# A change to a kernel

A Trainium2 kernel in Tile. Each change is traced through the code before it is run; then its result is given, and at the end why.

## The inputs

From the reference program:

~~~python
D_MODEL = 1024
BATCH = 1
SEQ = 256
DEPTH = 4
N_MIXERS = 3
N_GDN = (DEPTH + 2) // 3
N_SB = (DEPTH + 1) // 3
N_DSA = DEPTH // 3
D_FF = 2816
NORM_EPS = 1e-6
ROPE_THETA = 500000.0
Q_BLOCK = 128
GDN_HEADS = 8
GDN_HEAD_DIM = 128
GDN_DIM = GDN_HEADS * GDN_HEAD_DIM
GDN_CONV = 4
GDN_CHUNK = 64
GDN_IN = 4 * GDN_DIM + 2 * GDN_HEADS
SB_HEADS = 8
SB_HEAD_DIM = 128
SB_DIM = SB_HEADS * SB_HEAD_DIM
DSA_HEADS = 8
DSA_Q_RANK = 384
DSA_KV_RANK = 256
DSA_ROPE_DIM = 32
DSA_NOPE_DIM = 96
DSA_QK_DIM = DSA_ROPE_DIM + DSA_NOPE_DIM
DSA_V_DIM = 128
DSA_IDX_HEADS = 8
DSA_IDX_DIM = 64
DSA_TOPK_MAX = 256
DSA_IN = DSA_Q_RANK + DSA_KV_RANK + DSA_ROPE_DIM + DSA_IDX_DIM + DSA_IDX_HEADS
DEPTH_2 = 2
GRID_W = 64
CTX_LEN = 256
HEAD_DIM = 64
NA_HEADS = D_MODEL // 2 // HEAD_DIM
NA_WIN_ROWS = 8
NA_WIN_COLS = 16
DIFF_HEAD_DIM = 64
DIFF_V_DIM = 2 * DIFF_HEAD_DIM
DIFF_HEADS = D_MODEL // 2 // DIFF_V_DIM
NA_WIDTH = NA_HEADS * HEAD_DIM
DIFF_V_WIDTH = DIFF_HEADS * DIFF_V_DIM
def setup_inputs(seed=0):
    out = dict(first_inputs(seed))
    for name, value in second_inputs(seed + 1).items():
        if name != "x":
            out[name + "_2"] = value
    return out
def setup_inputs(seed=0):
    import zlib
    import numpy as np
    out = dict(_drawn_inputs(seed))
    spreads = {}
    factors = {'dsa_ckv_norm': 7.393, 'na_rpb_2': 5.021}
    for name, (base, spread) in spreads.items():
        noise = np.random.default_rng([zlib.crc32(name.encode()), seed]).standard_normal(out[name].shape)
        drawn = base * np.exp(spread * noise) if base else spread * noise
        out[name] = jnp.asarray(drawn.astype(out[name].dtype))
    for name, factor in factors.items():
        out[name] = (out[name] * factor).astype(out[name].dtype)
    return out
~~~

## The kernel

This version passes the check below. Parts that the changes do not touch are left out, as marked.

~~~python
import math
from contextlib import ExitStack
import numpy as np
import concourse.bass as bass
import concourse.tile as tile
from concourse import mybir
F32 = mybir.dt.float32
F32R = mybir.dt.float32r
BF16 = mybir.dt.bfloat16
I32 = mybir.dt.int32
U8 = mybir.dt.uint8
AF = mybir.ActivationFunctionType
ALU = mybir.AluOpType
AX = mybir.AxisListType
PSUM = bass.MemoryType.PSUM
DRAM = bass.MemoryType.DRAM
P = 128
D = 1024
FF = 2816
NF = FF // 256
# ... lines 21 to 25 left out
class Net:
    def __init__(self, tc, es, a):
        self.tc, self.nc, self.a = tc, tc.nc, a
        pool = lambda name, **k: es.enter_context(tc.tile_pool(name=name, bufs=1, **k))
        self.cp = pool("const")
        self.wp = pool("weights")
        self.sp = pool("work")
        self.pp = pool("psum", space=PSUM)
        self.dp = pool("dram", space=DRAM)
        nc = self.nc
        self.x = [self.cp.tile([P, D], F32, tag=f"x{m}", name=f"x{m}") for m in range(2)]
        self.ident = self.cp.tile([P, P], F32, tag="ident", name="ident")
        self.ones = self.cp.tile([P, P], F32, tag="ones", name="ones")
        nc.sync.dma_start(self.ident, a["c_ident"])
        nc.gpsimd.memset(self.ones, 1.0)
    def ps(self, tag, name=None):
        return self.pp.tile([P, 512], F32, tag=tag, name=name or tag, bufs=4 if tag == "acc" else 2)
    def t1(self, name, dt=F32):
        return self.sp.tile([P, 256], dt, tag="t1", name=name, bufs=6)
    def t2(self, name, dt=F32):
        return self.sp.tile([P, 512], dt, tag="t2", name=name, bufs=6)
    def m8(self, name, dt=F32):
        return self.sp.tile([P, 2048], dt, tag="m8", name=name, bufs=8)
    def small(self, name, n=16, dt=F32, bufs=2):
        if n <= 32:
            return self.sp.tile([P, 32], dt, tag="sm", name=name, bufs=40)[:, :n]
        return self.sp.tile([P, n], dt, tag=name, name=name, bufs=bufs)
    def cst(self, name):
        return self.sp.tile([P, 512], F32, tag="cst", name=name, bufs=1)
    def bcast(self, row, name):
        t = self.sp.tile([P, D], F32, tag="bc", name=name, bufs=4)
        self.nc.sync.dma_start(t, row.partition_broadcast(P))
        return t
    def rsqrt(self, y, v, name="rsq"):
        nc = self.nc.vector
        n = v.shape[1]
        t = self.small(name + "t", 16)[:, :n]
        h = self.small(name + "h", 16)[:, :n]
# ... lines 64 to 71 stand in the diff
        sq = self.sp.tile([P, D], BF16, tag="t2", name="sq", bufs=6)
        st = self.small(f"st{m}", 4)
        nc.scalar.activation(sq, x, AF.Square, accum_out=st[:, 0:1])
        nc.vector.tensor_scalar(st[:, 1:2], st[:, 0:1], 1.0 / D, EPS, op0=ALU.mult, op1=ALU.add)
        self.rsqrt(st[:, 2:3], st[:, 1:2], f"rs{m}")
        return st[:, 2:3]
    def split(self, hi, lo, src):
        self.nc.scalar.copy(hi, src)
        self.nc.vector.tensor_sub(lo, src, hi.bitcast(F32))
    def to_feature(self, src, hi, lo, k0, m):
        p = self.ps("tr")
        for k in range(4):
            self.nc.tensor.transpose(p[:, k * P:(k + 1) * P], src[:, k * P:(k + 1) * P], self.ident)
        ms = slice(m * P, (m + 1) * P)
        self.split(hi[:, k0:k0 + 4, ms], lo[:, k0:k0 + 4, ms], p.rearrange("p (k t) -> p k t", k=4))
    def xtiles(self):
        return (self.sp.tile([P, 8, 256], F32R, tag="xTh", name="xTh", bufs=1),
                self.sp.tile([P, 8, 256], F32R, tag="xTl", name="xTl", bufs=1))
    def norm(self, x, g, shift=None, defer=False, out=None):
# ... lines 91 to 93 left out
        for m in range(2):
            if not defer:
                rs.append(self.rstd(x[m], m))
            for n in range(2):
                sl = slice(n * 512, (n + 1) * 512)
# ... lines 99 to 111 left out
        raw = self.wp.tile([P, 2048], F32, tag="wraw", name="wraw", bufs=3)
        hi = self.wp.tile([P, 2048], F32R, tag="whi", name="whi", bufs=3)
# ... lines 114 to 119 left out
        mm = self.nc.tensor.matmul
        (ah, al), (bh, bl) = lhs, rhs
        mm(p, ah, bh, start=start, stop=False)
        mm(p, ah, bl, start=False, stop=False)
        mm(p, al, bh, start=False, stop=stop)
    def load_k(self, src, nk, cw, kpg):
        out = []
        for k0 in range(0, nk, kpg):
            kn = min(kpg, nk - k0)
            h, l = self.weights(src(k0, kn), kn, cw)
            out += [(h[:, k], l[:, k]) for k in range(kn)]
        return out
    def proj(self, x, src, nk, cw, evac, kpg=4, tag="acc", tiles=range(2)):
# ... lines 133 to 140 left out
    def proj_t(self, x, src, nk, cw, evac, kpg=4, tag="acc", sub=P):
        w = self.load_k(src, nk, cw, kpg)
        xh, xl = x
        for c in range(0, cw // sub):
            if c % 2 == 0:
                bank = self.ps(tag)
            p = bank[:sub, (c % 2) * 256:(c % 2 + 1) * 256]
            for k in range(nk):
                h, l = w[k]
                cs = slice(c * sub, (c + 1) * sub)
                self.mm3t(p, (h[:, cs], l[:, cs]), (xh[:, k, :], xl[:, k, :]), k == 0, k == nk - 1)
            evac(c, p)
    def mm3t(self, p, w, x, start, stop):
        mm = self.nc.tensor.matmul
        (wh, wl), (xh, xl) = w, x
        mm(p, wh, xh, start=start, stop=False)
        mm(p, wh, xl, start=False, stop=False)
        mm(p, wl, xh, start=False, stop=stop)
    def add_out(self, x, w_out, oh, ol, gate=None):
        nc = self.nc
        for n in range(2):
            sl = slice(n * 512, (n + 1) * 512)
            def evac(m, p):
                if gate is not None:
                    t = self.t2("og")
                    nc.vector.tensor_mul(t, p, gate[:, sl])
                    nc.vector.tensor_add(x[m][:, sl], t, x[m][:, sl])
                else:
                    nc.vector.tensor_add(x[m][:, sl], p, x[m][:, sl])
# ... lines 170 to 172 left out
        for kg in range(2):
# ... lines 174 to 181 left out
        p = self.ps("gu")
# ... lines 183 to 191 left out
    def ffn(self, x, wgu, wd, g, shift=None, gate=None):
        nc, mm = self.nc, self.nc.tensor.matmul
        defer = shift is None
        xh, xl, rs = self.norm(x, g, shift, defer)
        def gate_up(f):
            w = self.gu_weights(wgu, f)
            pt = self.ps("tr")
            for m in range(2):
                h = self.hidden((xh, xl), w, m, rs[m] if defer else None)
                for j in range(2):
                    o = j * 256 + m * P
                    nc.tensor.transpose(pt[:, o:o + P], h[:, j * P:(j + 1) * P], self.ident)
            hh, hl = self.t2("hh", F32R), self.t2("hl", F32R)
            self.split(hh, hl, pt)
            return hh, hl
        acc = [[self.ps("acc") for n in range(2)] for m in range(2)]
        def down(f, hT):
            hh, hl = hT
            h, l = self.weights(wd[f], 2, 1024)
            for m in range(2):
                for n in range(2):
                    ns = slice(n * 512, (n + 1) * 512)
                    for k in range(2):
                        ms = slice(k * 256 + m * P, k * 256 + (m + 1) * P)
                        self.mm3(acc[m][n], (hh[:, ms], hl[:, ms]), (h[:, k, ns], l[:, k, ns]),
                                 f == 0 and k == 0, f == NF - 1 and k == 1)
# ... lines 218 to 223 stand in the diff
        down(NF - 1, prev)
        for m in range(2):
            for n in range(2):
                sl = slice(n * 512, (n + 1) * 512)
                if gate is None:
                    nc.vector.scalar_tensor_tensor(x[m][:, sl], acc[m][n], 0.5, x[m][:, sl], op0=ALU.mult, op1=ALU.add)
                else:
                    t = self.t2("fg")
                    nc.vector.scalar_tensor_tensor(t, acc[m][n], 0.5, gate[:, sl], op0=ALU.mult, op1=ALU.mult)
                    nc.vector.tensor_add(x[m][:, sl], t, x[m][:, sl])
    def gdn(self, j, g):
        nc, mm, a = self.nc, self.nc.tensor.matmul, self.a
        v_ = nc.vector
        H = 8
        w_in = a["gdn_w_zba"][j]
        x = self.norm(self.x, g)[:2]
        cst = self.cst("gdn_cst")
        nc.gpsimd.dma_start(cst[:, :2 * P], a["c_gdn"])
        utri, madd, ng, cw = cst[:, :P], cst[:, P:2 * P], cst[:, 2 * P:3 * P], cst[:, 3 * P:3 * P + 96]
        msk = self.sp.tile([P, 6 * P], U8, tag="msk", name="gdn_msk", bufs=1)
        mf = self.m8("mskf")[:, :6 * P]
        nc.gpsimd.dma_start(mf, a["c_gdn_mask"])
        nc.gpsimd.tensor_copy(msk, mf)
        nc.gpsimd.dma_start(cw, a["gdn_conv"][j])
        cw = cw.rearrange("p (t w) -> p t w", w=4)
        par = self.small("gpar", 16, bufs=1)
        nc.gpsimd.dma_start(par[:, 0:8], a["gdn_dt_bias"][j].partition_broadcast(P))
        nc.gpsimd.dma_start(par[:, 8:16], a["gdn_a_log"][j].partition_broadcast(P))
# ... lines 252 to 258 stand in the diff
                    nc.scalar.activation(sz[:, m, c0:1024], p[:, :330], AF.Silu)
# ... lines 260 to 268 stand in the diff
        hb = lambda c: c[:, None, :].to_broadcast([P, 2, H])
        b, t = col("g_b"), col("g_t")
        v_.tensor_copy(two(b), ba[:, :, 0:8])
        v_.tensor_add(two(t), ba[:, :, 8:16], hb(par[:, 0:8]))
        nea = self.small("g_ea", 8)
        nc.scalar.activation(nea, par[:, 8:16], AF.Exp)
        ab, e = self.small("g_ab", 32), self.small("g_e", 32)
        v_.scalar_tensor_tensor(ab[:, :16], b, -1.0, b, op0=ALU.mult, op1=ALU.max)
        v_.scalar_tensor_tensor(ab[:, 16:], t, -1.0, t, op0=ALU.mult, op1=ALU.max)
        nc.scalar.activation(e, ab, AF.Exp, scale=-1.0)
        beta, d = col("g_beta"), col("g_d")
        v_.tensor_scalar(d, e[:, :16], 1.0, None, op0=ALU.add)
# ... lines 281 to 285 left out
        v_.tensor_scalar(s, ea, 2.0, None, op0=ALU.add)
# ... lines 287 to 292 left out
        v_.scalar_tensor_tensor(q, q, 1.0, s, op0=ALU.add, op1=ALU.mult)
        v_.tensor_scalar(t, t, 0.0, None, op0=ALU.max)
        v_.scalar_tensor_tensor(t, q, 2.0, t, op0=ALU.mult, op1=ALU.add)
        gg = col("g_g")
        v_.scalar_tensor_tensor(two(gg), two(t), -1.0, hb(nea), op0=ALU.mult, op1=ALU.mult)
        p = self.ps("tr")
# ... lines 299 to 304 left out
        for h in range(H):
            if h % 4 == 0:
                dec.append(self.m8("dec")[:, :1536].rearrange("p (h i) -> p h i", h=4))
            if h % 2 == 0:
                p = self.ps("tr")
            for m in range(2):
                o = (h % 2) * 256 + m * P
                c = m * 8 + h
                mm(p[:, o:o + P], gg[:, c:c + 1].to_broadcast([P, P]), utri, start=True, stop=True)
            if h % 2 == 1:
                tm = self.t2("tm")
                v_.tensor_add(tm.rearrange("p (q i) -> p q i", q=4), p.rearrange("p (q i) -> p q i", q=4),
                              madd[:, None, :].to_broadcast([P, 4, P]))
                for hh in (h - 1, h):
                    o = (hh % 2) * 256
                    dh = dec[-1][:, hh % 4]
                    nc.scalar.activation(dh[:, :P], tm[:, o:o + P], AF.Exp, bias=ngl[:, hh:hh + 1])
# ... lines 322 to 369 stand in the diff
            for c in range(4):
                dh = dec[hg][:, c]
                p = self.ps("acc")
                mm(p, qk[:, c, 0, :P], qk[:, c].rearrange("p c t -> p (c t)"), start=True, stop=True)
                v_.scalar_tensor_tensor(ua0[hg][:, c], p.rearrange("p (c i) -> p c i", c=2), nb[:, c:c + 1],
                                        dh[:, None, :256].to_broadcast([P, 2, 256]), op0=ALU.mult, op1=ALU.mult)
                if c % 2 == 0:
                    p1 = self.ps("acc")
                pp = p1[:, (c % 2) * 256:(c % 2 + 1) * 256].rearrange("p (c i) -> p c i", c=2)
# ... lines 379 to 450 stand in the diff
                mm(hp(p, h), ua0[hg][:, h % 4, 0, P:], hp(w0, h), start=True, stop=True)
            r1 = self.t2("r1")
# ... lines 453 to 459 stand in the diff
                for h in hn:
                    mm(hp(p, h), ua0[hg][:, h % 4, 1, m * P:(m + 1) * P], hp(w0, h), start=True, stop=m == 0)
                    if m:
                        mm(hp(p, h), ua1[:, h, 1, :], hp(w1, h), start=False, stop=True)
                v_.tensor_tensor(o[:, m, sl].rearrange("p (h d) -> p h d", h=4), p.rearrange("p (h d) -> p h d", h=4),
                                 nsq[:, m * 8 + hg * 4:m * 8 + hg * 4 + 4, None].to_broadcast([P, 4, P]), op=ALU.mult)
        oh, ol = self.xtiles()
        for m in range(2):
            sq = self.sp.tile([P, D], F32, tag="bc", name="osq", bufs=4)
            nc.gpsimd.tensor_tensor(sq, o[:, m], o[:, m], op=ALU.mult)
            ss, rr = self.small("o_ss", 8), self.small("o_r", 8)
            ov = o[:, m].rearrange("p (h d) -> p h d", h=H)
            v_.tensor_reduce(ss, sq.rearrange("p (h d) -> p h d", h=H), AX.X, ALU.add)
            v_.tensor_scalar(ss, ss, 1.0 / P, EPS, op0=ALU.mult, op1=ALU.add)
            self.rsqrt(rr, ss, "ors")
            nc.gpsimd.tensor_tensor(sz[:, m], sz[:, m], o[:, m], op=ALU.mult)
            v_.tensor_tensor(ov, sz[:, m].rearrange("p (h d) -> p h d", h=H), rr[:, :, None].to_broadcast([P, H, P]), op=ALU.mult)
# ... lines 477 to 482 stand in the diff
        scale = P ** -0.5
        x = self.norm(self.x, g)[:2]
        cst = self.cst("sb_cst")
        nc.gpsimd.dma_start(cst[:, :3 * P], a["c_sb"])
        later, madd, mone = cst[:, :P], cst[:, P:2 * P], cst[:, 2 * P:3 * P]
        src = lambda c: lambda k0, kn: a["sb_w_in"][j, c, k0 // 4]
# ... lines 489 to 491 left out
        def to_sbuf(t, h0):
            def evac(c, p):
                nc.scalar.copy(t[:, h0 + c], p)
            return evac
        for n in range(2):
            self.proj_t(x, src(2 + n), 8, 512, to_sbuf(k, n * 4))
            self.proj_t(x, src(n), 8, 512, to_sbuf(q, n * 4))
        for n in range(2):
            def evac(m, p):
                v_.tensor_copy(v[:, m, n * 512:(n + 1) * 512], p)
            self.proj(x, src(4 + n), 8, 512, evac)
        oh, ol = self.xtiles()
        for h in range(8):
            z = self.ps("acc")
# ... lines 506 to 520 left out
            s = self.ps("acc")
# ... lines 522 to 526 left out
            p = self.ps("tr")[:, :256]
            hs = slice(h * P, (h + 1) * P)
# ... lines 529 to 532 left out
    def rope(self, out1, out2, x1, x2, cos, sin, shape, tmp):
        nc = self.nc
        t1, t2 = tmp
        nc.vector.tensor_mul(t1, x1, cos)
        nc.gpsimd.tensor_tensor(t2, x2, sin, op=ALU.mult)
        nc.vector.tensor_sub(out1, t1, t2)
        nc.vector.tensor_mul(t1, x2, cos)
        nc.gpsimd.tensor_tensor(t2, x1, sin, op=ALU.mult)
        nc.vector.tensor_add(out2, t1, t2)
    def transposed(self, src, n, evac, tag="tr"):
# ... lines 543 to 546 left out
    def dsa(self, j, g):
        nc, mm, a = self.nc, self.nc.tensor.matmul, self.a
        v_ = nc.vector
        H = 8
        cst = self.cst("dsa_cst")
# ... lines 552 to 556 left out
        gn = self.sp.tile([P, D], F32, tag="bc", name="dsa_g", bufs=4)
        for o, n, name in ((0, 384, "dsa_cq_norm"), (384, 256, "dsa_ckv_norm"), (640, 64, "dsa_kidx_norm")):
            nc.gpsimd.dma_start(gn[:, o:o + n], a[name][j].partition_broadcast(P))
        inv = self.small("dsa_inv", 3, bufs=1)
# ... lines 561 to 565 left out
        for c0 in (0, 372):
            def evac(m, p):
                nc.scalar.activation(pj[:, m, c0:c0 + 372], p, AF.Copy, scale=rs[m])
# ... lines 569 to 599 left out
            p = self.ps("tr")
# ... lines 601 to 604 left out
            p = self.ps("tr")
# ... lines 606 to 643 left out
                    bank = self.ps("acc")
# ... lines 645 to 662 left out
        for n in range(2):
            def evac_q(m, p):
                hs = slice(4 * n, 4 * n + 4)
# ... lines 666 to 689 left out
        scale = P ** -0.5
        for h in range(H):
            bank = self.ps("acc")
            pT = self.ps("tr")
# ... lines 694 to 702 left out
            pt = self.t2("pt")
            nc.scalar.copy(pt[:, :256], pT[:, :256])
            v_.tensor_copy(pt[:, 384:], pT[:, 384:])
            p = self.ps("acc")[:, :256]
            hs = slice(h * P, (h + 1) * P)
            mm(p, v[:, 0, hs], pt[:, :256], start=True, stop=False)
            mm(p[:, P:], v[:, 1, hs], pt[:, 384:], start=False, stop=True)
            self.split(oh[:, h], ol[:, h], p)
        return oh, ol
    def softmax(self, s, normalize=True):
        nc = self.nc
        st = self.small("smx", 4, bufs=6)
        nc.vector.tensor_reduce(st[:, 0:1], s, AX.X, ALU.max, negate=True)
        nc.scalar.activation(s, s, AF.Exp, bias=st[:, 0:1], accum_out=st[:, 1:2])
        nc.vector.reciprocal(st[:, 2:3], st[:, 1:2])
        if normalize:
            nc.vector.tensor_scalar(s, s, st[:, 2:3], None, op0=ALU.mult)
# ... lines 720 to 753 stand in the diff
        g = self.bcast(self.a["norm_g_2"][i, n], "mg")
        s = self.mod_row(i, 3 * n + 1, ctx)
        self.nc.vector.scalar_tensor_tensor(g, s, 1.0, g, op0=ALU.add, op1=ALU.mult)
        return g, self.mod_row(i, 3 * n, ctx)
    def ctx_ffn_up(self):
        nc, a = self.nc, self.a
        cx = [self.sp.tile([P, D], F32, tag="bc", name="cx", bufs=4) for m in range(2)]
        xt = (self.m8("cxh", F32R).rearrange("p (k t) -> p k t", k=8),
              self.m8("cxl", F32R).rearrange("p (k t) -> p k t", k=8))
        self.hid = self.dp.tile([NF, P, 512], F32, tag="hid", name="hid", bufs=1)
        for m in range(2):
            nc.sync.dma_start(cx[m], a["ctx_2"][m * P:(m + 1) * P])
            r = self.rstd(cx[m], m)
            nc.vector.tensor_scalar(cx[m], cx[m], r, None, op0=ALU.mult)
        gs = self.small("cgs", 24, bufs=1).rearrange("p (r k) -> p r k", r=3)
        nc.gpsimd.dma_start(gs[:, 0], a["norm_g_2"][0, 0].rearrange("(k p) -> p k", p=P))
        nc.gpsimd.dma_start(gs[:, 1], self.mod[0][1, D:2 * D].rearrange("(k p) -> p k", p=P))
        nc.gpsimd.dma_start(gs[:, 2], self.mod[0][1, 0:D].rearrange("(k p) -> p k", p=P))
        nc.vector.scalar_tensor_tensor(gs[:, 0], gs[:, 1], 1.0, gs[:, 0], op0=ALU.add, op1=ALU.mult)
        for k in range(8):
            p = self.ps("tr")[:, :256]
            for m in range(2):
                nc.tensor.transpose(p[:, m * P:(m + 1) * P], cx[m][:, k * P:(k + 1) * P], self.ident)
            t = self.t1("cxm")
            nc.vector.tensor_scalar(t, p, gs[:, 0, k:k + 1], gs[:, 2, k:k + 1], op0=ALU.mult, op1=ALU.add)
            self.split(xt[0][:, k], xt[1][:, k], t)
        return xt
    def ctx_up_chunk(self, xt, f):
        nc = self.nc
        w = self.gu_weights(self.a["ffn_gu_2"][0, 0], f)
        pt = self.ps("tr")
        for m in range(2):
            h = self.hidden(xt, w, m, None)
            for j in range(2):
                o = j * 256 + m * P
                nc.tensor.transpose(pt[:, o:o + P], h[:, j * P:(j + 1) * P], self.ident)
        t = self.t2("chid")
        nc.scalar.copy(t, pt)
        nc.gpsimd.dma_start(self.hid[f], t)
    def ctx_down(self, n):
        nc, a = self.nc, self.a
        if n == 0:
            self.cnew = self.dp.tile([256, D], F32, tag="cnew", name="cnew", bufs=1)
        sl = slice(n * 512, (n + 1) * 512)
        acc = [self.ps("gu") for m in range(2)]
        for f2 in range(0, NF, 2):
            fn = min(2, NF - f2)
            h, l = self.weights(a["ffn_down_ctx"][n, :, 2 * f2:2 * f2 + 2 * fn], 2 * fn, 512)
            for f in range(f2, f2 + fn):
                t = self.t2("chid")
                nc.gpsimd.dma_start(t, self.hid[f])
                hh, hl = self.t2("hh", F32R), self.t2("hl", F32R)
                self.split(hh, hl, t)
                for k in range(2):
                    for m in range(2):
                        ms = slice(k * 256 + m * P, k * 256 + (m + 1) * P)
                        kk = (f - f2) * 2 + k
                        self.mm3(acc[m], (hh[:, ms], hl[:, ms]), (h[:, kk], l[:, kk]),
                                 f == 0 and k == 0, f == NF - 1 and k == 1)
        gate = self.t2("cgate")
        nc.gpsimd.dma_start(gate, self.mod[0][1, 2 * D + n * 512:2 * D + (n + 1) * 512].partition_broadcast(P))
        for m in range(2):
            c = self.t2("cres")
            nc.gpsimd.dma_start(c, a["ctx_2"][m * P:(m + 1) * P, sl])
            t = self.t2("cy")
            nc.vector.scalar_tensor_tensor(t, acc[m], 0.5, gate, op0=ALU.mult, op1=ALU.mult)
            nc.vector.tensor_add(t, t, c)
            nc.gpsimd.dma_start(self.cnew[m * P:(m + 1) * P, sl], t)
    def attend(self, j):
        nc, mm, a = self.nc, self.nc.tensor.matmul, self.a
        v_ = nc.vector
# ... lines 825 to 828 left out
        ct = (self.m8("cxh", F32R).rearrange("p (k t) -> p k t", k=8),
              self.m8("cxl", F32R).rearrange("p (k t) -> p k t", k=8))
# ... lines 831 to 833 left out
        lv = self.t1("lamv")
# ... lines 835 to 843 left out
        cst = self.cst("att_cst")
# ... lines 845 to 860 left out
        src = lambda c: lambda k0, kn: a["attn_w_in_2"][j, c, k0 // 4]
# ... lines 862 to 867 left out
            def evac(m, p):
                r = self.t2("rot")
                pv = p.rearrange("p (h f c) -> p h f c", h=8, c=2)
                rv = r.rearrange("p (h f c) -> p h f c", h=8, c=2)
                c, s = (rot[:, m, None, i].to_broadcast([P, 8, 32]) for i in range(2))
                u = self.t1("rotu").rearrange("p (h f) -> p h f", h=8)
                v_.tensor_tensor(rv[:, :, :, 0], pv[:, :, :, 0], c, op=ALU.mult)
                v_.tensor_tensor(u, pv[:, :, :, 1], s, op=ALU.mult)
                nc.gpsimd.tensor_tensor(rv[:, :, :, 0], rv[:, :, :, 0], u, op=ALU.subtract)
                u = self.t1("rotu").rearrange("p (h f) -> p h f", h=8)
                v_.tensor_tensor(rv[:, :, :, 1], pv[:, :, :, 0], s, op=ALU.mult)
                v_.tensor_tensor(u, pv[:, :, :, 1], c, op=ALU.mult)
                nc.gpsimd.tensor_tensor(rv[:, :, :, 1], rv[:, :, :, 1], u, op=ALU.add)
                self.transposed(r, 4, lambda p: nc.scalar.copy(t[:, :, m * P:(m + 1) * P], p.rearrange("p (c t) -> p c t", c=4)))
# ... lines 882 to 892 left out
                            bank = self.ps("acc")
# ... lines 894 to 901 left out
                        p = self.ps("acc")
# ... lines 903 to 914 left out
        scale = 64 ** -0.5
        def weights_t(s, m, pt):
            p = self.ps("tr")
# ... lines 918 to 920 left out
        for hp in range(4):
            bank = self.ps("acc")
            for hh in range(2):
                h, o = 2 * hp + hh, 64 * hh
                pt = self.sp.tile([P, D], F32, tag="bc", name="pT", bufs=4).rearrange("p (c t) -> p c t", c=4)
                for m in range(2):
                    p = self.ps("acc")
# ... lines 928 to 942 left out
                    p = self.ps("acc")
# ... lines 944 to 953 left out
                p = self.ps("tr")
# ... lines 955 to 957 left out
                p = self.ps("acc")[:, :P]
# ... lines 959 to 961 left out
        for m in range(2):
            od = ods[m]
            ov = od.rearrange("p (h d) -> p h d", h=4)
            sq = self.t2("odsq")
            nc.gpsimd.tensor_tensor(sq, od, od, op=ALU.mult)
            ss, rr = self.small("od_ss", 4), self.small("od_r", 4)
# ... lines 968 to 974 left out
    def conv_mix(self, j, g, shift):
        nc, a = self.nc, self.a
        v_ = nc.vector
        x = self.norm(self.x, g, shift)[:2]
        cw = self.small("cmw", 24, bufs=1)
        nc.gpsimd.dma_start(cw, a["conv_w_2"][j])
        cw = cw.rearrange("p (t w) -> p t w", w=3)
        oh = self.m8("cmh", F32R).rearrange("p (k t) -> p k t", k=8)
        ol = self.m8("cml", F32R).rearrange("p (k t) -> p k t", k=8)
        src = lambda c: lambda k0, kn: a["conv_w_in_2"][j, c, k0 // 4]
        for n in range(2):
# ... lines 986 to 989 left out
            def evac_h(c, p):
                u, v, ct = cg[:, c], vv[:, c], n * 4 + c
# ... lines 992 to 1000 left out
            self.proj_t(x, src(n), 8, 512, evac_b)
        return oh, ol
    def final(self, g, out):
        nc = self.nc
        for m in range(2):
            r = self.rstd(self.x[m], m)
            for n in range(2):
                sl = slice(n * 512, (n + 1) * 512)
                t = self.t2("fin")
                nc.vector.scalar_tensor_tensor(t, self.x[m][:, sl], r, g[:, sl], op0=ALU.mult, op1=ALU.mult)
                nc.sync.dma_start(out[m * P:(m + 1) * P, sl], t)
    def run(self, out, stop=None):
        nc, a = self.nc, self.a
        for m in range(2):
# ... lines 1015 to 1023 stand in the diff
        n = 0
        def done():
            nonlocal n
            n += 1
            if n == stop:
                for m in range(2):
# ... lines 1030 to 1042 stand in the diff
            self.ffn(self.x, a["ffn2_gu"][i], a["ffn2_w_down"][i], self.bcast(a["ffn2_norm"][i], "g"))
            if done():
                return
# ... lines 1046 to 1051 left out
        for i in range(2):
            for s in range(3):
# ... lines 1054 to 1062 left out
                    q = s // 2
                    self.ffn(self.x, a["ffn_gu_2"][i, q], a["ffn_w_down_2"][i, q], *self.mod_norm(i, s),
                             gate=self.mod_row(i, 3 * s + 2))
# ... lines 1066 to 1083 stand in the diff
def _gate_up(gate, up):
    f = lambda w: w.reshape(2, 4, P, NF, 256).transpose(3, 0, 2, 1, 4)
    return np.stack([f(gate), f(up)], axis=3)
def _layout(i):
    each = lambda w, f: np.stack([f(x) for x in w])
    b512 = lambda w: each(w, lambda x: _blocks(x, 512, 4))
    down = lambda w: w.reshape(NF, 2, P, D).transpose(0, 2, 1, 3)
# ... lines 1091 to 1095 left out
    for n in ("mix_norm", "final_norm", "gdn_dt_bias", "gdn_a_log", "gdn_norm", "dsa_w_in", "dsa_cq_norm", "dsa_ckv_norm",
              "dsa_kidx_norm", "dsa_w_uq", "dsa_w_qidx", "dsa_w_uk", "dsa_w_uv", "mod_b_2", "norm_g_2", "diff_lambda_2",
# ... lines 1098 to 1116 left out
def _constants():
# ... lines 1118 to 1130 left out
    def inv(theta, r):
        return (f(theta) ** (-np.arange(r // 2, dtype=f) * f(2.0 / r))).astype(f)
    t = np.arange(256)
    rope = np.concatenate(table(t, inv(500000.0, 32)) + table(t, inv(500000.0, 16)), axis=1)
# ... lines 1135 to 1140 left out
    st = np.clip(q - 8, 0, 48)
    cm = np.where((k >= st) & (k < st + 16), 0.0, NEG)
    out["c_colmask"] = np.concatenate([cm, cm], axis=0)
    return {n: np.ascontiguousarray(v, dtype=f) for n, v in out.items()}
def build(shapes, stop=None):
    import concourse.bacc as bacc
# ... lines 1147 to 1153 stand in the diff
    from concourse.bass_utils import run_bass_kernel_spmd
    arrays = {n: np.ascontiguousarray(v) for n, v in _layout({k: np.asarray(v) for k, v in inputs.items()}).items()}
    arrays.update(_constants())
    nc = build({n: (v.shape, v.dtype) for n, v in arrays.items()})
    r = run_bass_kernel_spmd(nc, [{f"in_{n}": v for n, v in arrays.items()}], core_ids=[0])
    return r.results[0]["out_0"].reshape(1, 256, D)
~~~

## The check

Each version is built for the chip and then run in the instruction-level simulator with its race detector on. The run must end, and the outputs must be finite and agree with the reference within bounds. A version can fail by a data race, a semaphore race, a deadlock, NaN or inf, wrong values, a read of memory that it has not written, or a refusal by the build. The simulator fills memory that was never written with NaN and refuses most reads of bytes that still belong to an earlier tile. Tile gives a tile its slot at its first write; tiles of one tag take their slots in the order in which the code first writes them, while other ready work may be reordered; a deadlock over slots is found when the kernel is built.

## Change 1, to the kernel above

~~~diff
--- before.py
+++ after.py
@@ -64,8 +64,11 @@
         nc.tensor_scalar(y.bitcast(I32), v.bitcast(I32), -0.5, 1597463007.0, op0=ALU.mult, op1=ALU.add)
         nc.tensor_scalar(h, v, -0.5, None, op0=ALU.mult)
         for _ in range(3):
-            nc.tensor_mul(t, y, y)
-            nc.tensor_mul(t, t, h)
+            if n == 1:
+                nc.scalar_tensor_tensor(t, y, y, h, op0=ALU.mult, op1=ALU.mult)
+            else:
+                nc.tensor_mul(t, y, y)
+                nc.tensor_mul(t, t, h)
             nc.scalar_tensor_tensor(y, t, 1.5, y, op0=ALU.add, op1=ALU.mult)
     def rstd(self, x, m):
         nc = self.nc
@@ -218,6 +221,7 @@
         prev = None
         for f in range(NF):
             cur = gate_up(f)
+            next(self.mod_steps, None)
             if prev is not None:
                 down(f - 1, prev)
             prev = cur
@@ -252,7 +256,7 @@
         nc.gpsimd.dma_start(ng, a["gdn_norm"][j].partition_broadcast(P))
         sz = self.m8("sz").rearrange("p (m n) -> p m n", m=2)
         ba = self.small("ba", 32).rearrange("p (m n) -> p m n", m=2)
-        for c0, w in ((0, 348), (348, 346), (694, 346)):
+        def project_z(c0, w):
             def evac(m, p):
                 if c0 == 694:
                     v_.tensor_copy(ba[:, m], p[:, 330:346])
@@ -260,9 +264,7 @@
                 else:
                     nc.scalar.activation(sz[:, m, c0:c0 + w], p, AF.Silu)
             self.proj(x, lambda k0, kn: dense_2d(w_in, k0, kn, c0, w), 8, w, evac)
-        for m in range(2):
-            szv = sz[:, m].rearrange("p (h d) -> p h d", h=H)
-            nc.gpsimd.tensor_tensor(szv, szv, ng[:, None, :].to_broadcast([P, H, P]), op=ALU.mult)
+        project_z(694, 346)
         def col(name):
             return self.small(name, 16)
         two = lambda t: t.rearrange("p (m h) -> p m h", m=2)
@@ -322,48 +324,43 @@
                     nc.scalar.activation(dh[:, P:2 * P], p[:, o + P:o + 2 * P], AF.Exp, bias=ngl[:, 16 + hh:17 + hh])
                     nc.scalar.activation(dh[:, 2 * P:], tm[:, o + P:o + 2 * P], AF.Exp, bias=ngl[:, 8 + hh:9 + hh])
         vt = self.m8("vt").rearrange("p (m n) -> p m n", m=2)
-        ua0 = []
+        ua0, ST = [], []
         ua1 = self.m8("ua1").rearrange("p (h c i) -> p h c i", h=H, c=2)
-        nsq = self.small("nsq", 16)
-        for hg in range(2):
-            qk = self.m8("qk").rearrange("p (h c t) -> p h c t", h=4, c=2)
-            ss = self.ps("tr", "ss")
-            pv = None
-            vts = []
-            def conv(kind):
-                def evac(c, p):
-                    ct = kind * 8 + hg * 4 + c
-                    acc = self.t1("cacc")
-                    nc.scalar.activation(acc, p, AF.Copy, scale=cw[:, ct, 3:4])
-                    for sh in (1, 2, 3):
-                        v_.scalar_tensor_tensor(acc[:, sh:], p[:, :256 - sh], cw[:, ct, 3 - sh:4 - sh], acc[:, sh:],
-                                                op0=ALU.mult, op1=ALU.add)
-                    if kind == 2:
-                        vc = self.t1("vc")
-                        nc.scalar.activation(vc, acc, AF.Silu)
-                        for m in range(2):
-                            nc.tensor.transpose(pv[m][:, c * P:(c + 1) * P], vc[:, m * P:(m + 1) * P], self.ident)
-                        return
-                    o = qk[:, c, 1 - kind]
-                    nc.scalar.activation(o, acc, AF.Silu)
-                    sq = self.t1("sqt")
-                    nc.gpsimd.tensor_tensor(sq, o, o, op=ALU.mult)
-                    for m in range(2):
-                        cc = kind * 8 + m * 4 + c
-                        mm(ss[:, cc:cc + 1], sq[:, m * P:(m + 1) * P], self.ones[:, 0:1], start=True, stop=True)
-                return evac
-            def project(kind):
-                self.proj_t(x, lambda k0, kn: a["gdn_w_qkv"][j, kind * 2 + hg, k0 // 4], 8, 512, conv(kind))
-            project(1)
-            project(0)
+        nsq, rin = self.small("nsq", 16), self.small("g_ri", 16)
+        def conv(kind, hg, out):
+            def evac(c, p):
+                ct = kind * 8 + hg * 4 + c
+                acc = self.t1("cacc")
+                nc.scalar.activation(acc, p, AF.Copy, scale=cw[:, ct, 3:4])
+                for sh in (1, 2, 3):
+                    v_.scalar_tensor_tensor(acc[:, sh:], p[:, :256 - sh], cw[:, ct, 3 - sh:4 - sh], acc[:, sh:],
+                                            op0=ALU.mult, op1=ALU.add)
+                out(c, acc)
+            self.proj_t(x, lambda k0, kn: a["gdn_w_qkv"][j, kind * 2 + hg, k0 // 4], 8, 512, evac)
+        qks, sss = [None, None], [None, None]
+        def project_qk(kind, hg):
+            if qks[hg] is None:
+                qks[hg] = self.m8("qk").rearrange("p (h c t) -> p h c t", h=4, c=2)
+                sss[hg] = self.ps("tr", "ss")
+            qk, ss = qks[hg], sss[hg]
+            def out(c, acc):
+                o = qk[:, c, 1 - kind]
+                nc.scalar.activation(o, acc, AF.Silu)
+                sq = self.t1("sqt")
+                nc.scalar.activation(sq, o, AF.Square)
+                for m in range(2):
+                    cc = kind * 8 + m * 4 + c
+                    mm(ss[:, cc:cc + 1], sq[:, m * P:(m + 1) * P], self.ones[:, 0:1], start=True, stop=True)
+            conv(kind, hg, out)
+        def scores(hg):
+            qk, ss = qks[hg], sss[hg]
             sv, r = self.small("g_sv", 16), self.small("g_r", 16)
             v_.tensor_scalar(sv, ss[:, :16], EPS, None, op0=ALU.add)
             self.rsqrt(r, sv, "grs")
             hs = slice(hg * 4, hg * 4 + 4)
-            nb, rinv = self.small("g_nb", 8), self.small("g_ri", 8)
-            nsv = two(nsq)[:, :, hs]
-            v_.tensor_scalar(nsv, two(r[:, :8]), -(P ** -0.5), None, op0=ALU.mult)
-            v_.tensor_mul(rinv, sv[:, 8:], r[:, 8:])
+            nb = self.small("g_nb", 8)
+            v_.tensor_scalar(two(nsq)[:, :, hs], two(r[:, :8]), -(P ** -0.5), None, op0=ALU.mult)
+            v_.tensor_tensor(two(rin)[:, :, hs], two(sv[:, 8:]), two(r[:, 8:]), op=ALU.mult)
             v_.tensor_mul(nb, r[:, 8:], r[:, 8:])
             v_.scalar_tensor_tensor(two(nb), two(nb), -1.0, two(beta)[:, :, hs], op0=ALU.mult, op1=ALU.mult)
             ua0.append(self.m8("ua0").rearrange("p (h c i) -> p h c i", h=4, c=2))
@@ -379,72 +376,49 @@
                 mm(pp, qk[:, c, 0, P:], qk[:, c, :, P:], start=True, stop=True)
                 v_.scalar_tensor_tensor(ua1[:, hg * 4 + c], pp, nb[:, 4 + c:5 + c],
                                         dh[:, None, 256:].to_broadcast([P, 2, P]), op0=ALU.mult, op1=ALU.mult)
+            inv = self.gdn_inverse(hg, ua0[hg], ua1[:, hs], msk)
+            next(inv)
+            return inv
+        def project_v(hg):
             pv = [self.ps("acc", f"pv{m}") for m in range(2)]
-            project(2)
+            def out(c, acc):
+                vc = self.t1("vc")
+                nc.scalar.activation(vc, acc, AF.Silu)
+                for m in range(2):
+                    nc.tensor.transpose(pv[m][:, c * P:(c + 1) * P], vc[:, m * P:(m + 1) * P], self.ident)
+            conv(2, hg, out)
             for m in range(2):
                 v_.tensor_tensor(vt[:, m, hg * 512:(hg + 1) * 512].rearrange("p (h d) -> p h d", h=4),
                                  pv[m].rearrange("p (h d) -> p h d", h=4),
-                                 rinv[:, m * 4:m * 4 + 4, None].to_broadcast([P, 4, P]), op=ALU.mult)
-        U = lambda t, h: ua0[h // 4][:, h % 4, 0, :P] if t == 0 else ua1[:, h, 0, :]
-        su = self.dp.tile([P, 2, H, P], F32, tag="su", name="su", bufs=1)
-        for hg in range(2):
-            nc.scalar.dma_start(su[:, 0, hg * 4:hg * 4 + 4], ua0[hg][:, :, 0, :P])
-        nc.scalar.dma_start(su[:, 1], ua1[:, :, 0, :])
-        bl = self.t1("bl").rearrange("p (j i) -> p j i", j=16)
-        flat = su.rearrange("j t h i -> j (t h) i")
-        for blk in range(8):
-            nc.scalar.dma_start(bl[blk * 16:(blk + 1) * 16],
-                                flat[blk * 16:(blk + 1) * 16, :, blk * 16:(blk + 1) * 16].rearrange("j t i -> t j i"))
-        T16, S16, pr = self.t1("T16"), self.t1("S16"), self.t1("pr16")
-        T16 = T16.rearrange("p (i c) -> p i c", i=16)
-        nc.gpsimd.memset(T16, 0.0)
-        for i in range(16):
-            nc.gpsimd.memset(T16[:, i, i:i + 1], 1.0)
-        for i in range(1, 16):
-            pv_ = pr[:, :i * i].rearrange("p (c j) -> p c j", c=i)
-            v_.tensor_tensor(pv_, T16[:, 0:i, 0:i].rearrange("p j c -> p c j"),
-                             bl[:, 0:i, i:i + 1].rearrange("p j o -> p o j").to_broadcast([P, i, i]), op=ALU.mult)
-            v_.tensor_reduce(T16[:, i, 0:i], pv_, AX.X, ALU.add)
-        S16 = S16.rearrange("p (i c) -> p i c", i=16)
-        v_.tensor_copy(S16, T16.rearrange("p i c -> p c i"))
-        S = self.m8("S").rearrange("p (h i) -> p h i", h=16)
-        T = self.m8("T").rearrange("p (h i) -> p h i", h=16)
-        for full, scr, src in ((S, self.scr[0], S16), (T, self.scr[1], T16)):
-            for blk in range(8):
-                bs = slice(blk * 16, (blk + 1) * 16)
-                nc.scalar.dma_start(scr[bs, :, bs].rearrange("i t c -> t i c"), src[bs])
-            nc.scalar.dma_start(full, scr)
-        mb = msk.rearrange("p (l i) -> p l i", l=6)
-        for lv in range(3):
-            for q in range(4):
-                qs = slice(q * 4, q * 4 + 4)
-                four = lambda t: t.rearrange("p (h i) -> p h i", h=4)
-                bc = lambda c: mb[:, c:c + 1, :].to_broadcast([P, 4, P])
-                p = self.ps("acc")
-                for h in range(4):
-                    th = q * 4 + h
-                    mm(p[:, h * P:(h + 1) * P], U(th // 8, th % 8), T[:, th], start=True, stop=True)
-                x1 = self.t2("x1")
-                nc.scalar.copy(x1, p)
-                ps_ = self.ps("acc")
-                for h in range(4):
-                    mm(ps_[:, h * P:(h + 1) * P], x1[:, h * P:(h + 1) * P], S[:, q * 4 + h], start=True, stop=True)
-                if lv < 2:
-                    pt = self.ps("acc")
-                    for h in range(4):
-                        mm(pt[:, h * P:(h + 1) * P], S[:, q * 4 + h], x1[:, h * P:(h + 1) * P], start=True, stop=True)
-                    v_.copy_predicated(T[:, qs], bc(3 + lv), four(pt))
-                v_.copy_predicated(S[:, qs], bc(lv), four(ps_))
-        w = self.m8("gw").rearrange("p (m n) -> p m n", m=2)
+                                 rin[:, m * 8 + hg * 4:m * 8 + hg * 4 + 4, None].to_broadcast([P, 4, P]), op=ALU.mult)
+        project_qk(1, 0)
+        project_qk(0, 0)
+        inv0 = scores(0)
+        project_qk(1, 1)
+        next(inv0)
+        project_qk(0, 1)
+        inv1 = scores(1)
+        project_v(0)
+        ST.append(next(inv0))
+        next(inv1)
+        project_v(1)
+        ST.append(next(inv1))
+        project_z(0, 348)
+        project_z(348, 346)
+        for m in range(2):
+            szv = sz[:, m].rearrange("p (h d) -> p h d", h=H)
+            nc.gpsimd.tensor_tensor(szv, szv, ng[:, None, :].to_broadcast([P, H, P]), op=ALU.mult)
         o = self.m8("go").rearrange("p (m n) -> p m n", m=2)
         hp = lambda t, h: t[:, (h % 4) * P:(h % 4 + 1) * P]
         for hg in range(2):
             hn = range(hg * 4, hg * 4 + 4)
             sl = slice(hg * 512, (hg + 1) * 512)
-            w0, w1 = w[:, 0, sl], w[:, 1, sl]
+            w = self.sp.tile([P, D], F32, tag="bc", name="gw", bufs=4)
+            w0, w1 = w[:, :512], w[:, 512:]
+            S = ST[hg]
             p = self.ps("acc")
             for h in hn:
-                mm(hp(p, h), S[:, h], vt[:, 0, h * P:(h + 1) * P], start=True, stop=True)
+                mm(hp(p, h), S[:, 0, h % 4], vt[:, 0, h * P:(h + 1) * P], start=True, stop=True)
             nc.scalar.copy(w0, p)
             p = self.ps("acc")
             for h in hn:
@@ -453,7 +427,7 @@
             v_.tensor_add(r1, p, vt[:, 1, sl])
             p = self.ps("acc")
             for h in hn:
-                mm(hp(p, h), S[:, 8 + h], hp(r1, h), start=True, stop=True)
+                mm(hp(p, h), S[:, 1, h % 4], hp(r1, h), start=True, stop=True)
             nc.scalar.copy(w1, p)
             for m in range(2):
                 p = self.ps("acc")
@@ -477,6 +451,55 @@
             for n in range(2):
                 self.to_feature(o[:, m, n * 512:(n + 1) * 512], oh, ol, 4 * n, m)
         return oh, ol
+    def gdn_inverse(self, hg, ua0, ua1, msk):
+        nc, mm, v_ = self.nc, self.nc.tensor.matmul, self.nc.vector
+        U = lambda th: ua0[:, th % 4, 0, :P] if th < 4 else ua1[:, th % 4, 0, :]
+        scr = self.scr[hg]
+        def blocks(t):
+            return bass.AP(tensor=t.tensor, offset=t.offset, ap=[[16 * 129, 64], [P, 16], [1, 16]])
+        rows = lambda t: t[:, :P].rearrange("t j i -> j t i")
+        q = nc.gpsimd
+        q.dma_start(scr[0][0:4, :P].rearrange("t j i -> j t i"), ua0[:, :, 0, :P])
+        q.dma_start(scr[0][4:8, :P].rearrange("t j i -> j t i"), ua1[:, :, 0, :])
+        bl, T16, S16, pr = (self.t1(n)[:64].rearrange("p (i c) -> p i c", i=16) for n in ("bl", "T16", "S16", "pr16"))
+        q.dma_start(bl, blocks(scr[0]))
+        yield
+        nc.gpsimd.memset(T16, 0.0)
+        nc.gpsimd.memset(T16.rearrange("p i c -> p (i c)")[:, 0:256:17], 1.0)
+        for i in range(1, 16):
+            pv = pr.rearrange("p i c -> p (i c)")[:, :i * i].rearrange("p (c j) -> p c j", c=i)
+            v_.tensor_tensor(pv, T16[:, 0:i, 0:i].rearrange("p j c -> p c j"),
+                             bl[:, 0:i, i:i + 1].rearrange("p j o -> p o j").to_broadcast([64, i, i]), op=ALU.mult)
+            v_.tensor_reduce(T16[:, i, 0:i], pv, AX.X, ALU.add)
+        v_.tensor_copy(S16, T16.rearrange("p i c -> p c i"))
+        st = self.m8("ST").rearrange("p (s t h i) -> p s t h i", s=2, t=2, h=4)
+        S, T = st[:, 0], st[:, 1]
+        q.dma_start(blocks(scr[2]), T16)
+        q.dma_start(T.rearrange("p t h i -> p (t h) i"), rows(scr[2]))
+        q.dma_start(blocks(scr[1]), S16)
+        q.dma_start(S.rearrange("p t h i -> p (t h) i"), rows(scr[1]))
+        yield
+        mb = msk.rearrange("p (l i) -> p l i", l=6)
+        four = lambda t: t.rearrange("p (h i) -> p h i", h=4)
+        bc = lambda c: mb[:, c:c + 1, :].to_broadcast([P, 4, P])
+        hp = lambda t, h: t[:, h * P:(h + 1) * P]
+        for lv in range(3):
+            for t in range(2):
+                p = self.ps("acc")
+                for h in range(4):
+                    mm(hp(p, h), U(t * 4 + h), T[:, t, h], start=True, stop=True)
+                x1 = self.t2("x1")
+                nc.scalar.copy(x1, p)
+                p = self.ps("acc")
+                for h in range(4):
+                    mm(hp(p, h), hp(x1, h), S[:, t, h], start=True, stop=True)
+                if lv < 2:
+                    pt = self.ps("acc")
+                    for h in range(4):
+                        mm(hp(pt, h), S[:, t, h], hp(x1, h), start=True, stop=True)
+                    v_.copy_predicated(T[:, t], bc(3 + lv), four(pt))
+                v_.copy_predicated(S[:, t], bc(lv), four(p))
+        yield S
     def stick(self, j, g):
         nc, mm, a = self.nc, self.nc.tensor.matmul, self.a
         v_ = nc.vector
@@ -720,34 +743,43 @@
         return st[:, 2:3]
     def mod_start(self):
         nc, a = self.nc, self.a
-        cv = self.small("cvec", 16, bufs=1)
-        nc.sync.dma_start(cv, a["c_vec"])
-        nc.scalar.activation(cv, cv, AF.Silu)
-        st = self.cp.tile([P, 8, P], F32R, tag="cstat", name="cstat")
-        nc.gpsimd.memset(st.bitcast(F32), 0.0)
-        src = cv.rearrange("p (k r) -> p k r", r=2)
-        self.split(st[:, :, 0:2], st[:, :, 2:4], src)
-        self.cstat = st
-        self.mraw = [self.dp.tile([4, 9 * D], F32, tag=f"mraw{i}", name=f"mraw{i}", bufs=1) for i in range(2)]
+        self.cv = self.cp.tile([P, 16], F32, tag="cvec", name="cvec")
+        nc.sync.dma_start(self.cv, a["c_vec"])
+        nc.scalar.activation(self.cv, self.cv, AF.Silu)
+        self.onesr = self.cp.tile([P, P], F32R, tag="onesr", name="onesr")
+        nc.vector.tensor_copy(self.onesr, self.ones)
         self.mod = [self.dp.tile([2, 9 * D], F32, tag=f"mod{i}", name=f"mod{i}", bufs=1) for i in range(2)]
-    def mod_chunk(self, i, n):
-        nc, mm = self.nc, self.nc.tensor.matmul
-        w = self.load_k(lambda k0, kn: self.a["mod_w_2"][i, n, k0 // 4], 8, 512, 4)
-        p = self.ps("gu")
-        for k in range(8):
-            mm(p, self.cstat[:, k, :], w[k][0], start=k == 0, stop=False)
-            mm(p, self.cstat[:, k, :], w[k][1], start=False, stop=k == 7)
-        r = self.t2("mrow")
-        nc.vector.tensor_copy(r[:4], p[:4])
-        nc.gpsimd.dma_start(self.mraw[i][:, n * 512:(n + 1) * 512], r[:4])
-    def mod_end(self, i):
-        nc = self.nc
-        t = self.t2("mfin")[:, :360].rearrange("p (r f) -> p r f", r=5)
-        nc.gpsimd.dma_start(t[:, :4], self.mraw[i].rearrange("r (p f) -> p r f", p=P))
-        nc.gpsimd.dma_start(t[:, 4], self.a["mod_b_2"][i].rearrange("(p f) -> p f", p=P))
-        nc.vector.tensor_add(t[:, 0:2], t[:, 0:2], t[:, 2:4])
-        nc.vector.tensor_add(t[:, 0:2], t[:, 0:2], t[:, 4:5].to_broadcast([P, 2, 72]))
-        nc.gpsimd.dma_start(self.mod[i].rearrange("r (p f) -> p r f", p=P), t[:, 0:2])
+        self.mod_steps = self.mod_work()
+    def mod_work(self):
+        nc, a, mm = self.nc, self.a, self.nc.tensor.matmul
+        for i in range(2):
+            for n in range(18):
+                rows = (0, 1) if i == 0 and n < 10 else (0,)
+                cs = slice(n * 512, (n + 1) * 512)
+                acc = self.m8("macc").rearrange("p (r n) -> p r n", n=512)
+                for r in rows:
+                    nc.gpsimd.memset(acc[:, r], 0.0)
+                    nc.sync.dma_start(acc[0:1, r], a["mod_b_2"][i:i + 1, cs])
+                for kg in range(2):
+                    w = self.m8("mraw").rearrange("p (k n) -> p k n", k=4)
+                    nc.sync.dma_start(w, a["mod_w_2"][i, n, kg])
+                    for r in rows:
+                        for k in range(4):
+                            c = (kg * 4 + k) * 2 + r
+                            nc.vector.scalar_tensor_tensor(acc[:, r], w[:, k], self.cv[:, c:c + 1], acc[:, r],
+                                                           op0=ALU.mult, op1=ALU.add)
+                    if kg == 0:
+                        yield
+                for r in rows:
+                    h, l = self.t2("mh", F32R), self.t2("ml", F32R)
+                    self.split(h, l, acc[:, r])
+                    p = self.ps("tr")
+                    mm(p, self.onesr, h, start=True, stop=False)
+                    mm(p, self.onesr, l, start=False, stop=True)
+                    o = self.t2("mo")
+                    nc.scalar.copy(o[:1], p[:1])
+                    nc.gpsimd.dma_start(self.mod[i][r:r + 1, cs], o[:1])
+                yield
     def mod_row(self, i, n, ctx=0):
         return self.bcast(self.mod[i][ctx, n * D:(n + 1) * D], f"m{n}")
     def mod_norm(self, i, n, ctx=0):
@@ -1015,9 +1047,11 @@
             nc.sync.dma_start(self.x[m], a["x"][m * P:(m + 1) * P])
         zero = self.m8("zero")
         nc.gpsimd.memset(zero, 0.0)
-        self.scr = [self.dp.tile([P, 16, P], F32, tag=f"scr{i}", name=f"scr{i}", bufs=1) for i in range(2)]
+        self.scr = [[self.dp.tile([8, P + 1, P], F32, tag=f"scr{i}{n}", name=f"scr{i}{n}", bufs=1) for n in range(3)]
+                    for i in range(2)]
         for t in self.scr:
-            nc.gpsimd.dma_start(t.rearrange("p h i -> p (h i)"), zero)
+            for n in (1, 2):
+                nc.gpsimd.dma_start(t[n][:, :P].rearrange("t j i -> j t i"), zero[:, :D].rearrange("p (t i) -> p t i", t=8))
         self.steps(out, stop)
     def steps(self, out, stop):
         a = self.a
@@ -1030,13 +1064,14 @@
                     self.nc.sync.dma_start(out[m * P:(m + 1) * P], self.x[m])
             return n == stop
         self.mod_start()
+        self.rest = self.fillers()
         for i in range(4):
             kind, j = i % 3, i // 3
             self.ffn(self.x, a["ffn1_gu"][i], a["ffn1_w_down"][i], self.bcast(a["ffn1_norm"][i], "g"))
             if done():
                 return
             o = (self.gdn, self.stick, self.dsa)[kind](j, self.bcast(a["mix_norm"][i], "g"))
-            self.fill(i)
+            self.fill((4, 4, 3, 2)[i])
             self.add_out(self.x, (a["gdn_w_out"], a["sb_w_out"], a["dsa_w_out"])[kind][j], *o)
             if done():
                 return
@@ -1066,18 +1101,17 @@
                 if done():
                     return
         self.final(self.bcast(a["final_g_2"], "g"), out)
-    def fill(self, i):
-        if i < 2:
-            for n in range(18):
-                self.mod_chunk(i, n)
-            self.mod_end(i)
-        elif i == 2:
-            xt = self.ctx_ffn_up()
-            for f in range(NF):
-                self.ctx_up_chunk(xt, f)
-        else:
-            for n in range(2):
-                self.ctx_down(n)
+    def fillers(self):
+        xt = self.ctx_ffn_up()
+        for f in range(NF):
+            self.ctx_up_chunk(xt, f)
+            yield
+        for n in range(2):
+            self.ctx_down(n)
+            yield
+    def fill(self, n):
+        for _ in range(n):
+            next(self.rest, None)
 def _blocks(w, cw, kn):
     K, N = w.shape
     return w.reshape(K // (P * kn), kn, P, N // cw, cw).transpose(3, 0, 2, 1, 4)
@@ -1147,7 +1181,7 @@
     nc = bacc.Bacc("TRN2", target_bir_lowering=False, num_devices=1)
     a = {n: nc.dram_tensor(f"in_{n}", s, mybir.dt.from_np(t), kind="ExternalInput").ap() for n, (s, t) in shapes.items()}
     out = nc.dram_tensor("out_0", (256, D), F32, kind="ExternalOutput").ap()
-    with tile.TileContext(nc) as tc, ExitStack() as es:
+    with tile.TileContext(nc, schedule_with_timeline_sim=True) as tc, ExitStack() as es:
         Net(tc, es, a).run(out, stop)
     return nc
 def kernel(**inputs):
~~~

### Trace

1. Hunks in order.
   - rsqrt: for n == 1, two multiplies become one `scalar_tensor_tensor`.
   - ffn: `next(self.mod_steps, None)` once per f.
   - gdn: `project_z(c0, w)`, with 694 early and 0 and 348 late.
   - gdn: `project_qk`, `scores`, `project_v`; tags m8, t1, sm, and PSUM "tr"/"acc"; `rin` replaces `rinv`.
   - gdn: `su` and the 16-wide inverse go; `gw` moves to tag "bc"; `S` is indexed `[:, t, h % 4]`.
   - New generator `gdn_inverse`, with DRAM `scr[hg][0..2]` and hand-built access patterns.
   - `mod_chunk`/`mod_end` become `mod_work` (macc and mraw in m8, mh/ml/mo in t2, "tr").
   - run: six `scr` tiles [8, 129, 128], two of each three zeroed.
   - steps: `fillers()` spread 4, 4, 3, 2.
   - build: `schedule_with_timeline_sim=True`.

2. rsqrt. `scalar_tensor_tensor(t, y, y, h, ...)` gives (y*y)*h with y as a [P,1] pointer scalar. The Trainium skill's Vector page permits a [P,1] scalar read per partition. Same value as before; y and h are written earlier in the function. Closed.

3. Are the mod rows written before they are read? `mod_work` yields twice per n, so 2 * 18 * 2 = 72 steps. One ffn takes 11. Before the layer 0 fill, steps 1 to 10 finish n = 0..4, and step 11 stops halfway in n = 5. `ctx_ffn_up` reads `self.mod[0][1, 0:D]` and `[D:2 * D]`, which is n = 0..3: written. The fills run 4 + 4 + 3 = 11 = NF chunks, then 2 `ctx_down`, which need columns 2D to 3D (n = 4, 5); 77 calls have passed by then. The eight ffns of the first part make 88 calls, above 72, so both mod tensors are complete before the second part. Context row 1 exists for n < 10, columns 0 to 5119 = 5D, which covers `mod_norm(0, 1, 1)` (rows 3 and 4). Which context rows `attend` uses lies in omitted lines.

4. mod arithmetic. `acc[:, r]` is zeroed, then row 0 takes the bias by DMA; Tile orders these overlapping writes on one tile. Each kg adds `w[:, k] * cv[:, c]`, with c = (kg*4 + k)*2 + r running 0..15, which fits cv's (k r) layout. The weight block [P,4,512] matches `load_k`'s old blocks. `onesr` times h plus l sums the 128 partitions, and row 0 goes out as [1,512]. `split` writes F32R operands as elsewhere. The matmul pair starts with start=True in its own bank. Values agree with the old product plus bias.

5. Does t2 (6) jam in the ffn? At a mod step prev and cur hold 4; mh and ml make 6. `mo` waits for the matmuls that release mh and ml. With two rows, the second ml waits for mo's DMA, which needs nothing later. No cycle. "tr" (2): `pt` is consumed by `split` before p needs more; the four "acc" banks are untouched.

6. Does m8 (8) jam in gdn? An odd 11 steps leaves one macc alive across layer 0's gdn. In first-write order after mskf dies: macc 1, sz 2, dec0 3, dec1 4, qk0 5, ua0_0 6, ua1 7. After `scores(0)`, qk0 and dec0 go, leaving 5. Then qk1 6, ST0 7, ua0_1 8: exactly full, with no need for a ninth. After `scores(1)`, qk1 and dec1 go: 6. vt 7, ST1 8, full again. `go` is first written in hg = 0, after the last read of ST0 (`mm(hp(p, h), S[:, 1, h % 4], hp(r1, h), ...)`) feeding w1; ST0 frees its slot. `gw` is not in m8 now. Layer 3: 77 calls, so no macc. The sequence has no circular wait.

7. m8 in layers 1 and 2. cxh and cxl now live from the first fill through the chunk ending layer 2, and 33 and 55 calls also leave a macc. So stick and dsa have 5 slots. stick shows k, q and v, three. dsa's allocations are in omitted lines; nothing printed shows more than five live. This remains an open risk.

8. t1 (6): bl waits from `scores` to the next segment, beside cacc, sqt or vc; then bl, T16, S16 and pr16 make 4. Released after the DMAs. "bc" (4): two gw, then osq; fine. PSUM: ss keeps one "tr"; `project_v` keeps two pv and rotates the other two "acc"; the inverse needs at most two live beyond a released one. Closed.

9. DRAM pattern. `blocks` steps 16*129 = 2064 over 64 rows. Block b's diagonal starts at 16b*128 + 16b = 2064b, and 8*2064 = 16512 = 129*128, the size of one head matrix, so entry 8 starts head 1 exactly. The last element is 63*2064 + 15*128 + 15 = 131967, below 132096. The gap row 128 is never touched. Who writes `scr[0]`? Two DMAs fill `scr[0][0:4]` from ua0 and `scr[0][4:8]` from ua1 before bl. `scr[1]` and `scr[2]` get zeros in run; only diagonal blocks change, also in layer 3. Could the DMA read pass the DMA write? The skill's DMA page says one queue does not order them; Tile's tracking on `t.tensor` must supply the wait, and the pattern is on the same tensor handle, with spans that overlap. Closed on that tracking.

10. Inverse values. `memset(...[:, 0:256:17], 1.0)` sets the 16 diagonals. i = 1 reads `bl[:, 0:1, 1:2]`; i = 8 uses 64 products; i = 15 uses 225 of 256. T goes through scr[2], S through scr[1]: as the old scr[1] and scr[0]. th = t*4 + h matches U: below 4 ua0, else ua1. Each level reads T then S, updates T (if lv < 2) then S as before. Generator: first `next` in `scores`, second alone, third yields S, for both halves.

11. rin: `two(rin)[:, :, hs]` is column m*8 + hg*4 + c, read back by `rin[:, m * 8 + hg * 4:...]`. Both halves are written before their `project_v`. sz: columns 694, 0 and 348 are all written before the ng multiply; x is read last by `project_z`, before `xtiles()` reuses its slot, which waits.

12. Operands: GpSimd touches no PSUM (the square moved to ScalarE from SBUF); DMAs move SBUF and DRAM only. The build flag's meaning is not stated; it names scheduling.

13. Weighing. No fault follows from the printed lines. The riskiest change is m8 with the held macc; in gdn it reaches eight and ST0's last read before `go` closes it. The remaining doubt is a slot deadlock in dsa, in omitted code. The forecast is that it passes.

Verdict before the run: it passes the check (chance of passing: 76 in 100).

### Result

The version passed the check.

## Why change 1 passed

A near version deadlocked:

~~~text
DeadlockException: Deadlock detected!
Tile gw_3273 (needed by I-3280, InstTensorCopy from kernel.py::404) is waiting for a slot of tag 'm8' of pool 'work' (bufs=8); all of that tag's slots are held by ST_2243, ST_2736, macc_1532, sz_1690, ua0_2180, ua0_2673, ua1_1854, vt_1853.
Tile whi_3600 (needed by I-3603, InstTensorCopy from kernel.py::82) is waiting for a slot of tag 'whi' (without tag= or offset=, a tile's tag is its name) of pool 'weights' (bufs=3); all of that tag's slots are held by whi_3516, whi_3522, whi_3594.
[cut]
~~~

From that version to this one (the hunks that bear on the fault; 6 others are left out):

~~~diff
--- before.py
+++ after.py
@@ -391,5 +409,4 @@
             szv = sz[:, m].rearrange("p (h d) -> p h d", h=H)
             nc.gpsimd.tensor_tensor(szv, szv, ng[:, None, :].to_broadcast([P, H, P]), op=ALU.mult)
-        w = self.m8("gw").rearrange("p (m n) -> p m n", m=2)
         o = self.m8("go").rearrange("p (m n) -> p m n", m=2)
         hp = lambda t, h: t[:, (h % 4) * P:(h % 4 + 1) * P]
@@ -397,5 +414,6 @@
             hn = range(hg * 4, hg * 4 + 4)
             sl = slice(hg * 512, (hg + 1) * 512)
-            w0, w1 = w[:, 0, sl], w[:, 1, sl]
+            w = self.sp.tile([P, D], F32, tag="bc", name="gw", bufs=4)
+            w0, w1 = w[:, :512], w[:, 512:]
             S = ST[hg]
             p = self.ps("acc")
~~~

The place closest to breaking is tag `m8` with eight slots. In layer 0's gdn an odd eleven `mod_steps` calls leave one `macc` alive. After `next(inv1)` the holders are `macc`, `sz`, both `ua0`, `ua1`, `vt` and both `ST`: exactly eight.

The near version's message lists those same eight while `gw` waits for a ninth, at an `InstTensorCopy`, likely `nc.scalar.copy(w0, p)`. None could leave. `ST` of the first half is last read by `mm(hp(p, h), S[:, 1, h % 4], hp(r1, h), start=True, stop=True)`, and `r1` comes from `w0`, the very write that was waiting. The `whi` wait in the message is likely a consequence.

This version takes `gw` from `self.sp.tile([P, D], F32, tag="bc", name="gw", bufs=4)`. The next first write in `m8` is then `go`, by `v_.tensor_tensor(o[:, m, sl]...`. It comes after the first half's last read of `ST[0]`, so that slot is free by then and `go` never needs a ninth.

The rule is from the check's text: a tile gets its slot at its first write, in code order within a tag. The count comes from the code, and the message confirms it.

The trace in hindsight. The forecast was right. Step 6 decided it: its count reaches eight with `macc`, and its eight names are those the near version's message prints. It noted that `gw` had left the tag and that `ST0` frees a slot before `go`.

Step 7 rested on left-out lines of dsa, step 3 on left-out lines of `attend`, step 9 on dependency tracking for the hand-built DRAM pattern, and step 12 on a build flag whose meaning is not printed. The result settles these for the build and the simulator: no slot cycle in dsa, no unwritten context row read, no race on `scr`. It settles nothing about the chip.

To carry over. When tiles held across generator segments fill a tag, count the holders, a leftover from a half-finished filler included, and check that some holder's last read does not depend, directly or through other waits, on the waiting write.
